# RWKV chunk loop on TensorE and S5 rotation loop on GpSimd: per-step semaphore helpers `identities()` and `powers()` reworked

A Trainium2 kernel in raw Bass, reviewed for correctness before it was run.

## The reference

~~~python
import math
import jax
import jax.numpy as jnp
from jax import lax
import numpy as np
D_MODEL = 1024
BATCH = 1
SEQ = 512
DEPTH = 2
N_META = 16
RMS_EPS = 1e-6
GN_EPS = 64e-5
RWKV_HEADS = 12
RWKV_HEAD_DIM = 64
RWKV_DIM = RWKV_HEADS * RWKV_HEAD_DIM
DECAY_LORA = 64
AAA_LORA = 64
GATE_LORA = 128
RWKV_COLS = 3 * RWKV_DIM + DECAY_LORA + AAA_LORA + GATE_LORA
S5_DIM = D_MODEL - RWKV_DIM
S5_GROUP = 16
S5_GROUPS = S5_DIM // S5_GROUP
S5_STATE = 64
EVEN_IN = RWKV_COLS + S5_DIM
FOX_HEADS = 16
FOX_HEAD_DIM = D_MODEL // FOX_HEADS
ODD_IN = 3 * D_MODEL + FOX_HEADS
Q_BLOCK = 128
D_FF = 2816
CONV_WIDTH = 3
N_EVEN = (DEPTH + 1) // 2
N_ODD = DEPTH // 2
kernel_name = 'hybrid_rwkv7_s5_fox_convffn'
def rms_norm(x, gain):
    xf = x.astype(jnp.float32)
    y = xf * lax.rsqrt(jnp.mean(xf * xf, axis=-1, keepdims=True) + RMS_EPS)
    return (y * gain.astype(jnp.float32)).astype(x.dtype)
def token_shift(p, mu):
    prev = jnp.pad(p, ((0, 0), (1, 0), (0, 0)))[:, :-1]
    return p + (prev - p) * mu
def rwkv7_step(state, inp):
    r_t, w_t, k_t, v_t, kk_t, ka_t = inp
    sa = jnp.einsum('bhvk,bhk->bhv', state, -kk_t)
    state = (state * w_t[:, :, None, :] + sa[..., None] * ka_t[:, :, None, :]
             + v_t[..., None] * k_t[:, :, None, :])
    return state, jnp.einsum('bhvk,bhk->bhv', state, r_t)
def rwkv7_mix(p, mu, w0, w2, a0, a2, g2, k_k, k_a, r_k, ln_w, ln_b):
    bsz, length, _ = p.shape
    hd = (bsz, length, RWKV_HEADS, RWKV_HEAD_DIM)
    p = token_shift(p.astype(jnp.float32), mu)
    splits = [RWKV_DIM, 2 * RWKV_DIM, 3 * RWKV_DIM, 3 * RWKV_DIM + DECAY_LORA,
              3 * RWKV_DIM + DECAY_LORA + AAA_LORA]
    r, k, v, wd, ad, gd = jnp.split(p, splits, axis=-1)
    w = -jax.nn.softplus(-(w0 + jnp.tanh(wd) @ w2)) - 0.5
    decay = jnp.exp(-jnp.exp(w))
    a = jax.nn.sigmoid(a0 + ad @ a2)
    g = jax.nn.sigmoid(gd) @ g2
    kk = (k * k_k).reshape(hd)
    kk = kk / jnp.maximum(jnp.sqrt(jnp.sum(kk * kk, axis=-1, keepdims=True)), 1e-12)
    k = k * (1.0 + (a - 1.0) * k_a)
    r, k, v, decay, a = [t.reshape(hd) for t in (r, k, v, decay, a)]
    xs = tuple(jnp.moveaxis(t, 1, 0) for t in (r, decay, k, v, kk, kk * a))
    state0 = jnp.zeros((bsz, RWKV_HEADS, RWKV_HEAD_DIM, RWKV_HEAD_DIM), jnp.float32)
    _, y = lax.scan(rwkv7_step, state0, xs)
    y = jnp.moveaxis(y, 0, 1)
    mean = jnp.mean(y, axis=-1, keepdims=True)
    var = jnp.mean((y - mean) ** 2, axis=-1, keepdims=True)
    y = ((y - mean) * lax.rsqrt(var + GN_EPS) * ln_w.reshape(RWKV_HEADS, RWKV_HEAD_DIM)
         + ln_b.reshape(RWKV_HEADS, RWKV_HEAD_DIM))
    bonus = jnp.sum(r * k * r_k, axis=-1, keepdims=True) * v
    return (y + bonus).reshape(bsz, length, RWKV_DIM) * g
def complex_linear_combine(e1, e2):
    ar1, ai1, br1, bi1 = e1
    ar2, ai2, br2, bi2 = e2
    return (ar2 * ar1 - ai2 * ai1,
            ar2 * ai1 + ai2 * ar1,
            ar2 * br1 - ai2 * bi1 + br2,
            ar2 * bi1 + ai2 * br1 + bi2)
def s5_mix(u, a_re, a_im, log_dt, b_re, b_im, c_re, c_im, d_skip, glu_w, glu_b):
    bsz, length, _ = u.shape
    f32 = jnp.float32
    uf = u.astype(f32)
    ug = uf.reshape(bsz, length, S5_GROUPS, S5_GROUP)
    a_re = a_re.astype(f32)
    a_im = a_im.astype(f32)
    dt = jnp.exp(log_dt.astype(f32))[:, None]
    mag = jnp.exp(a_re * dt)
    lam_re = mag * jnp.cos(a_im * dt)
    lam_im = mag * jnp.sin(a_im * dt)
    den = a_re * a_re + a_im * a_im
    z_re = ((lam_re - 1.0) * a_re + lam_im * a_im) / den
    z_im = (lam_im * a_re - (lam_re - 1.0) * a_im) / den
    bb_re = z_re[..., None] * b_re - z_im[..., None] * b_im
    bb_im = z_re[..., None] * b_im + z_im[..., None] * b_re
    bu_re = jnp.einsum('gnc,blgc->blgn', bb_re, ug)
    bu_im = jnp.einsum('gnc,blgc->blgn', bb_im, ug)
    shape_a = (1, length, S5_GROUPS, S5_STATE)
    elems = (jnp.broadcast_to(lam_re, shape_a), jnp.broadcast_to(lam_im, shape_a), bu_re, bu_im)
    _, _, h_re, h_im = lax.associative_scan(complex_linear_combine, elems, axis=1)
    y = (jnp.einsum('gcn,blgn->blgc', c_re, h_re)
         - jnp.einsum('gcn,blgn->blgc', c_im, h_im)).reshape(bsz, length, S5_DIM)
    y = jax.nn.gelu(y + d_skip * uf)
    return y * jax.nn.sigmoid(y @ glu_w + glu_b)
def fox_mix(p, b_f, q_gain, k_gain):
    bsz, length, _ = p.shape
    hd = (bsz, length, FOX_HEADS, FOX_HEAD_DIM)
    q, k, v, f_pre = jnp.split(p.astype(jnp.float32), [D_MODEL, 2 * D_MODEL, 3 * D_MODEL], axis=-1)
    q = rms_norm(q.reshape(hd), q_gain)
    k = rms_norm(k.reshape(hd), k_gain)
    v = v.reshape(hd)
    log_f = jax.nn.log_sigmoid(f_pre + b_f)
    cum = jnp.transpose(jnp.cumsum(log_f, axis=1), (0, 2, 1))
    q, k, v = [jnp.transpose(t, (0, 2, 1, 3)) for t in (q, k, v)]
    scale = FOX_HEAD_DIM ** -0.5
    n_blocks = (length - N_META) // Q_BLOCK
    bounds = [(0, N_META)] + [(N_META + i * Q_BLOCK, N_META + (i + 1) * Q_BLOCK)
                              for i in range(n_blocks)]
    outs = []
    for s0, s1 in bounds:
        logits = (jnp.einsum('bhqd,bhkd->bhqk', q[:, :, s0:s1], k[:, :, :s1]) * scale
                  + cum[:, :, s0:s1, None] - cum[:, :, None, :s1])
        causal = jnp.arange(s1)[None, :] <= jnp.arange(s0, s1)[:, None]
        probs = jax.nn.softmax(jnp.where(causal, logits, -jnp.inf), axis=-1)
        outs.append(jnp.einsum('bhqk,bhkd->bhqd', probs, v[:, :, :s1]))
    o = jnp.concatenate(outs, axis=2)
    return jnp.transpose(o, (0, 2, 1, 3)).reshape(bsz, length, D_MODEL)
def conv_gated_mlp(x, w_up, conv_w, conv_b, w_down):
    h = x @ w_up
    h = lax.conv_general_dilated(h, conv_w[:, None, :].astype(h.dtype), (1,),
                                 [(CONV_WIDTH - 1, 0)],
                                 dimension_numbers=('NWC', 'WIO', 'NWC'),
                                 feature_group_count=2 * D_FF) + conv_b
    gate, val = jnp.split(h, 2, axis=-1)
    return (jax.nn.silu(gate) * val) @ w_down
def setup_inputs(seed: int = 0) -> dict:
    key = jax.random.key(seed)
    ks = iter(jax.random.split(key, 40))
    f32 = jnp.float32
    def nrm(shape, scale):
        return scale * jax.random.normal(next(ks), shape, f32)
    n_lin = jnp.arange(RWKV_DIM, dtype=f32) / (RWKV_DIM - 1)
    w0_base = -6.5 + 5.0 * n_lin ** 0.85
    a_im_base = jnp.pi * jnp.arange(S5_STATE, dtype=f32)
    return {
        'x': nrm((BATCH, SEQ, D_MODEL), 1.0),
        'meta_tokens': nrm((N_META, D_MODEL), 1.0),
        'mix_norm': 1.0 + nrm((DEPTH, D_MODEL), 0.02),
        'ffn_norm': 1.0 + nrm((DEPTH, D_MODEL), 0.02),
        'even_w_in': nrm((N_EVEN, D_MODEL, EVEN_IN), D_MODEL ** -0.5),
        'even_w_out': nrm((N_EVEN, D_MODEL, D_MODEL), D_MODEL ** -0.5),
        'rwkv_mu': jax.random.uniform(next(ks), (N_EVEN, RWKV_COLS), f32),
        'rwkv_w0': w0_base[None] + nrm((N_EVEN, RWKV_DIM), 0.1),
        'rwkv_w2': nrm((N_EVEN, DECAY_LORA, RWKV_DIM), 0.1 * DECAY_LORA ** -0.5),
        'rwkv_a0': nrm((N_EVEN, RWKV_DIM), 0.1),
        'rwkv_a2': nrm((N_EVEN, AAA_LORA, RWKV_DIM), AAA_LORA ** -0.5),
        'rwkv_g2': nrm((N_EVEN, GATE_LORA, RWKV_DIM), GATE_LORA ** -0.5),
        'rwkv_k_k': 0.85 + nrm((N_EVEN, RWKV_DIM), 0.02),
        'rwkv_k_a': 1.0 + nrm((N_EVEN, RWKV_DIM), 0.02),
        'rwkv_r_k': nrm((N_EVEN, RWKV_HEADS, RWKV_HEAD_DIM), 0.1),
        'rwkv_ln_w': 1.0 + nrm((N_EVEN, RWKV_DIM), 0.02),
        'rwkv_ln_b': nrm((N_EVEN, RWKV_DIM), 0.02),
        's5_a_re': -0.5 + nrm((N_EVEN, S5_GROUPS, S5_STATE), 0.01),
        's5_a_im': a_im_base[None, None] + nrm((N_EVEN, S5_GROUPS, S5_STATE), 0.01),
        's5_log_dt': jax.random.uniform(next(ks), (N_EVEN, S5_GROUPS), f32,
                                        minval=math.log(1e-3), maxval=math.log(1e-1)),
        's5_b_re': nrm((N_EVEN, S5_GROUPS, S5_STATE, S5_GROUP), (2 * S5_GROUP) ** -0.5),
        's5_b_im': nrm((N_EVEN, S5_GROUPS, S5_STATE, S5_GROUP), (2 * S5_GROUP) ** -0.5),
        's5_c_re': nrm((N_EVEN, S5_GROUPS, S5_GROUP, S5_STATE), S5_STATE ** -0.5),
        's5_c_im': nrm((N_EVEN, S5_GROUPS, S5_GROUP, S5_STATE), S5_STATE ** -0.5),
        's5_d': nrm((N_EVEN, S5_DIM), 1.0),
        's5_glu_w': nrm((N_EVEN, S5_DIM, S5_DIM), S5_DIM ** -0.5),
        's5_glu_b': nrm((N_EVEN, S5_DIM), 0.02),
        'odd_w_in': nrm((N_ODD, D_MODEL, ODD_IN), D_MODEL ** -0.5),
        'odd_w_out': nrm((N_ODD, D_MODEL, D_MODEL), D_MODEL ** -0.5),
        'fox_b_f': jnp.linspace(1.0, 6.0, FOX_HEADS, dtype=f32)[None] + nrm((N_ODD, FOX_HEADS), 0.1),
        'fox_q_gain': 1.0 + nrm((N_ODD, FOX_HEAD_DIM), 0.02),
        'fox_k_gain': 1.0 + nrm((N_ODD, FOX_HEAD_DIM), 0.02),
        'ffn_w_up': nrm((DEPTH, D_MODEL, 2 * D_FF), D_MODEL ** -0.5),
        'ffn_conv_w': nrm((DEPTH, CONV_WIDTH, 2 * D_FF), CONV_WIDTH ** -0.5),
        'ffn_conv_b': nrm((DEPTH, 2 * D_FF), 0.02),
        'ffn_w_down': nrm((DEPTH, D_FF, D_MODEL), D_FF ** -0.5),
    }
def reference(x, meta_tokens, mix_norm, ffn_norm, even_w_in, even_w_out, rwkv_mu, rwkv_w0,
              rwkv_w2, rwkv_a0, rwkv_a2, rwkv_g2, rwkv_k_k, rwkv_k_a, rwkv_r_k, rwkv_ln_w,
              rwkv_ln_b, s5_a_re, s5_a_im, s5_log_dt, s5_b_re, s5_b_im, s5_c_re, s5_c_im, s5_d,
              s5_glu_w, s5_glu_b, odd_w_in, odd_w_out, fox_b_f, fox_q_gain, fox_k_gain,
              ffn_w_up, ffn_conv_w, ffn_conv_b, ffn_w_down):
    bsz = x.shape[0]
    meta = jnp.broadcast_to(meta_tokens[None].astype(x.dtype), (bsz, N_META, D_MODEL))
    h = jnp.concatenate([meta, x], axis=1)
    for layer in range(DEPTH):
        i = layer // 2
        hn = rms_norm(h, mix_norm[layer])
        if layer % 2 == 0:
            p = hn @ even_w_in[i]
            a_out = rwkv7_mix(p[..., :RWKV_COLS], rwkv_mu[i], rwkv_w0[i], rwkv_w2[i],
                              rwkv_a0[i], rwkv_a2[i], rwkv_g2[i], rwkv_k_k[i], rwkv_k_a[i],
                              rwkv_r_k[i], rwkv_ln_w[i], rwkv_ln_b[i])
            b_out = s5_mix(p[..., RWKV_COLS:], s5_a_re[i], s5_a_im[i], s5_log_dt[i],
                           s5_b_re[i], s5_b_im[i], s5_c_re[i], s5_c_im[i], s5_d[i],
                           s5_glu_w[i], s5_glu_b[i])
            mix = jnp.concatenate([a_out, b_out], axis=-1) @ even_w_out[i]
        else:
            p = hn @ odd_w_in[i]
            mix = fox_mix(p, fox_b_f[i], fox_q_gain[i], fox_k_gain[i]) @ odd_w_out[i]
        h = h + mix.astype(h.dtype)
        ffn = conv_gated_mlp(rms_norm(h, ffn_norm[layer]), ffn_w_up[layer], ffn_conv_w[layer],
                             ffn_conv_b[layer], ffn_w_down[layer])
        h = h + ffn.astype(h.dtype)
    return h[:, N_META:]
_drawn_inputs = setup_inputs
def setup_inputs(seed=0):
    import zlib
    import numpy as np
    out = dict(_drawn_inputs(seed))
    spreads = {}
    factors = {'ffn_norm': 2.989,
     'rwkv_w2': 8.0,
     'rwkv_a0': 2.915,
     'rwkv_k_k': 6.699,
     'rwkv_k_a': 4.829,
     'rwkv_ln_w': 5.679,
     'rwkv_ln_b': 5.338,
     's5_a_re': 64.0,
     's5_a_im': 25.928,
     's5_log_dt': 26.88,
     's5_b_re': 36.472,
     's5_b_im': 36.264,
     's5_c_re': 37.632,
     's5_c_im': 35.472,
     's5_glu_b': 34.697,
     'fox_q_gain': 8.0,
     'fox_k_gain': 23.94,
     'ffn_conv_b': 2.911}
    for name, (base, spread) in spreads.items():
        noise = np.random.default_rng([zlib.crc32(name.encode()), seed]).standard_normal(out[name].shape)
        drawn = base * np.exp(spread * noise) if base else spread * noise
        out[name] = jnp.asarray(drawn.astype(out[name].dtype))
    for name, factor in factors.items():
        out[name] = (out[name] * factor).astype(out[name].dtype)
    return out
~~~

## The kernel before

This version passed the check below.

Parts that the change does not touch are left out, as marked.

~~~python
from contextlib import ExitStack
import math
import concourse.bass as bass
from concourse import mybir
F32 = mybir.dt.float32
F32R = mybir.dt.float32r
ALU = mybir.AluOpType
ACT = mybir.ActivationFunctionType
AXX = mybir.AxisListType.X
ds = bass.ds
P = 128
D_MODEL = 1024
KD = D_MODEL // P
SEQ = 512
N_META = 16
T = SEQ + N_META
HT = T // 2
D_FF = 2816
KF = D_FF // P
RWKV_DIM = 768
PAIRS = RWKV_DIM // P
LORA = 64
S5_TILES = 2
N_STATE_TILES = 8
C = 64
CHUNKS = -(-T // C)
TP = CHUNKS * C
G3 = 3
FOX_PAIRS = 8
QT = 88
NQ = T // QT
RMS_EPS = 1e-6
GN_EPS = 64e-5
DECAY = math.exp(-0.5)
LN_SHIFT = 2.0 ** 30
MASKED = -(2.0 ** 100)
PC_MIX, PC_FFN, PC_MU, PC_W0, PC_A0, PC_KK, PC_KA, PC_RK, PC_LNW, PC_LNB, PC_SD, PC_GLB, PC_ARE, PC_AIM = (
    0, 16, 32, 52, 58, 64, 70, 76, 82, 88, 94, 96, 98, 106)
PC_CONV = 114
CONV_COLS = 4 * 2 * KF
N_PRM = PC_CONV + 2 * CONV_COLS
N_PRM_LOADS = 24
MIXED = (6, 7, 0, 1, 2, 3, 4, 5)
GEMMS = [("in0", 22, KD, 22), ("out0", 8, KD, 8), ("up0", 2 * KF, KD, 2 * KF), ("down0", 16, KF // 2, 8),
# ... lines 45 to 56 left out
def decoder_trunk(nc, a, out, stages=("mix0", "ffn0", "fox", "ffn1")):
    at = plan(stages)
    ctx = ExitStack()
    with ctx:
        base = [16512]
        END = 229368
# ... lines 63 to 82 left out
        H = keep("H", KD, T)
        PRM = keep("PRM", N_PRM)
        IDENT = keep("IDENT", P)
        BONES = keep("BONES", P)
        BONES64 = keep("BONES64", P)
        ONES = keep("ONES", P)
        EPS = keep("EPS", 4)
        GAINS = keep("GAINS", 2)
        MAG = keep("MAG", N_STATE_TILES)
        POW = keep("POW", N_STATE_TILES, 10, 2)
        PCH = keep("PCH", PAIRS, CHUNKS)
        RAW = keep("RAW", 2, KF // 2, P)
        wpos = keep.pos[0]
        WHI = keep("WHI", 2, KF // 2, P, dt=F32R)
        WLO = keep("WLO", 2, KF // 2, P, dt=F32R)
        wend = keep.pos[0]
        hpos = keep.pos[0]
        XNH = keep("XNH", KD, T, dt=F32R)
        XNL = keep("XNL", KD, T, dt=F32R)
        zpos = keep.pos[0]
        z = row(zpos)
        XIN = z("XIN", 5, D_MODEL)
        PRAW = z("PRAW", 6, P)
        SQ = z("SQ", 2, T)
        RST = z("RST", 2, HT)
        NT = z("NT", 2, T)
        z = row(zpos)
        GH = z("GH", KF, T, dt=F32R)
        GL = z("GL", KF, T, dt=F32R)
        CP = z("CP", 2, T + 2)
        CA = z("CA", 2, T)
        SG = z("SG", T)
        GT = z("GT", T)
        z = row(zpos)
        RKV = z("RKV", 20, TP)
        KK = z("KK", PAIRS, TP)
        AA = z("AA", PAIRS, TP)
        SIG = z("SIG", PAIRS, TP)
        r6 = z.pos[0]
        CS = z("CS", PAIRS, TP)
        PP = z("PP", PAIRS, CHUNKS, C + 1)
        UIN = z("UIN", S5_TILES, T)
        tail = z.pos[0]
        PB = put("PB", [P, 2, T + 1], F32, r6)
        DT = put("DT", [P, 2, T], F32, r6 + 2 * (T + 1) * 4 + 24)
        z = row(r6 + 9216)
        WB = z("WB", 2, N_STATE_TILES, P)
        BR = z("BR", 2, N_STATE_TILES, 16)
        BB = z("BB", 2, N_STATE_TILES, 16)
        S5V = z("S5V", 16, N_STATE_TILES)
        assert z.pos[0] <= tail - 4 * S5_TILES * T
        BBM = put("BBM", [P, 2, N_STATE_TILES, P], F32, zpos + 36864)
        U = put("U", [P, 2, N_STATE_TILES, T], F32, hpos)
        W2A2 = put("W2A2", [P, RWKV_DIM], F32, wpos)
        RESET = put("RESET", [P, TP], F32, wpos + 4 * RWKV_DIM)
        G2 = put("G2", [P, RWKV_DIM], F32, wpos)
        GLW = put("GLW", [P, 2, 2 * P], F32, wpos + 4 * RWKV_DIM)
        z = row(wpos)
        KR = z("KR", PAIRS, 3, C)
        BH = z("BH", PAIRS, C)
        KH = z("KH", PAIRS, C)
        VH = z("VH", PAIRS, C)
        MQA = z("MQA", PAIRS, 2, 2, C)
        SS0 = z("SS0", PAIRS, C)
        LVL = z("LVL", 5, P)
# ... lines 148 to 150 left out
        MQ = z("MQ", 2, C)
        assert z.pos[0] <= wend
        z = row(r6)
        AT = z("AT", PAIRS, 2, C)
        XX = z("XX", PAIRS, 2, C)
        XT = z("XT", PAIRS, 2, C)
        TM = z("TM", PAIRS, 2, C)
        BKT = z("BKT", PAIRS, 2, C)
        VT = z("VT", PAIRS, C)
        NG = z("NG", PAIRS, C)
        SA = z("SA", PAIRS, C)
        assert z.pos[0] <= tail - 4 * S5_TILES * T - 8 * T
        FC = put("FC", [P, 2, T], F32, tail - 4 * S5_TILES * T - 8 * T)
# ... lines 164 to 166 left out
        MK = put("MK", [P, 4, P], F32, zpos + 20 * 4 * TP)
        BOTH = put("BOTH", [P, P], F32, wpos + 4 * RWKV_DIM + 4 * TP)
        z = row(r6)
        RS6 = z("RS6", PAIRS, T)
        WC = z("WC", 2, N_STATE_TILES, P)
        CRAW = z("CRAW", 2, 2, 2, C)
# ... lines 173 to 176 left out
        QKV = z("QKV", 24, T)
        FRS = z("FRS", 16, T)
        PTT = z("PTT", 2, NQ, T)
        SS = z("SS", 2, T)
        PR = z("PR", 2, T)
        MX = z("MX", 2)
        SM = z("SM", 2)
        RC = z("RC", 2)
        CM = z("CM", QT)
        CUM = put("CUM", [P, 3, T], F32, zpos + 24 * T * 4 + 16 * T * 4)
        WF = put("WF", [P, KD, 16], F32, zpos + 24 * T * 4 + 16 * T * 4 + 3 * T * 4)
        BF = put("BF", [P, 1], F32, zpos + 24 * T * 4 + 16 * T * 4 + 3 * T * 4 + 512)
        FSQ = put("FSQ", [P, 2, T], F32, zpos + 24 * T * 4 + 16 * T * 4 + 3 * T * 4 + 1024)
        z = row(wpos)
        QS = z("QS", T)
        KS = z("KS", T)
        VF = z("VF", T)
        VS = z("VS", NQ, P)
        CB = z("CB", 2, T)
        RQ = z("RQ", 2, T)
        assert z.pos[0] <= wend
        OT = put("OT", [P, T], F32, zpos + 24 * T * 4)
        OUTB = put("OUTB", [P, 4, D_MODEL], F32, zpos)
        BK = ctx.enter_context(nc.psum_tensor("BK", [P, 8, 512], F32))
        cum_dram = nc.dram_tensor("cum_dram", [16, T], F32, kind="Internal").ap()
        sems = {}
        def S(name):
            if name not in sems:
                sems[name] = ctx.enter_context(nc.semaphore(name))
# ... lines 206 to 298 left out
            if "mix0" in stages:
                loads("in0")
                at_least(sp, "w_used", 22)
                sp.dma_start(W2A2[0:LORA, :], a["rwkv_w2"][0]).then_inc(S("lora_in"), 16)
                sp.dma_start(W2A2[LORA:2 * LORA, :], a["rwkv_a2"][0]).then_inc(S("lora_in"), 16)
                for s in range(2):
                    load("out0", 0, s)
                for g in range(2):
                    at_least(sp, f"y_out{g}", CHUNKS)
                    at_least(sp, f"state{g}", CHUNKS)
                sp.dma_start(G2[:, :], a["rwkv_g2"][0]).then_inc(S("post_in"), 16)
                sp.dma_start(GLW[:, :, :], a["s5_glu_w"][0].rearrange("(k p) n -> p k n", p=P)).then_inc(S("post_in"), 16)
                for i, key in enumerate(("s5_c_re", "s5_c_im")):
                    src = a[key][0].rearrange("g c n -> (g c) n").rearrange("(t r) n -> r t n", r=P)
                    for e in range(2):
                        sp.dma_start(CRAW[:, i, :, e, :], src).then_inc(S("post_in"), 16)
                u0 = at["out0"][0]
                with sp.Fori(1, 4) as i:
                    for s in range(2):
                        load("out0", i, s)
            if "ffn0" in stages:
                loads("up0")
                loads("down0")
            if "fox" in stages:
                loads("in1")
                at_least(sp, "ps_free", at["in1"][1] + 24)
                sp.dma_start(WF[:, :, :], a["odd_w_in"][0].rearrange("(k p) n -> p k n", p=P)[:, :, 3 * D_MODEL:]).then_inc(S("wf_in"), 16)
                sp.dma_start(BF[0:16, :], a["fox_b_f"][0].rearrange("(h o) -> h o", o=1)).then_inc(S("wf_in"), 16)
                for s in range(2):
                    load("out1", 0, s)
                at_least(sp, "cum", 1)
                sp.dma_start(cum_dram, CUM[0:16, 0, :]).then_inc(S("cum_out"), 16)
                at_least(sp, "cum_out", 16)
                def bias_rows(i):
                    at_least(sp, "fx_ss", 12 * i)
                    for e in range(2):
                        sp.dma_start(CB[:, e, :], cum_dram[ds(2 * i + e, 1), :].to_broadcast([P, T])).then_inc(S("cb_in"), 16)
                with sp.Fori(0, FOX_PAIRS) as i:
                    bias_rows(i)
                with sp.Fori(1, 4) as i:
                    for s in range(2):
                        load("out1", i, s)
            if "ffn1" in stages:
                loads("up1")
                loads("down1")
            for j in range(4):
                at_least(sp, "o_cp", 2 * j + 2)
                sp.dma_start(out[0, P * j:P * j + P, :], OUTB[:, j, :]).then_inc(S("stored"), 16)
            at_least(sp, "stored", 64)
        @block.gpsimd
        def _(po):
            od = Order(po, "po_order")
            def step(ins):
                od.done(ins)
                od.settle()
            step(po.memset(IDENT[:, :], 0.0))
            po.affine_select(out=IDENT[:, :], in_=IDENT[:, :], compare_op=ALU.not_equal, fill=1.0, base=0,
                             pattern=[[-1, P]], channel_multiplier=1).then_inc(S("ident"), 1)
            at_least(po, "ident", 1)
            for t, v in ((BONES, 1.0), (BONES64, 1.0 / 64)):
                step(po.memset(t[:, :], 0.0))
                step(po.memset(t[0:64, 0:64], v))
                step(po.memset(t[64:128, 64:128], v))
            for i, v in enumerate((RMS_EPS, GN_EPS, 0.5 * math.log(LN_SHIFT))):
                step(po.memset(EPS[:, i:i + 1], v))
            def channel_masks(mk, name):
                step(po.memset(mk[:, :, :], 0.0))
                for e in range(2):
                    for jj in range(4):
                        po.memset(mk[64 * e:64 * e + 64, jj, 16 * (2 * jj + e):16 * (2 * jj + e) + 16], 1.0)\
                            .then_inc(S(name), 1)
                        at_least(po, name, 4 * e + jj + 1)
            channel_masks(MK, "mk")
            po.memset(ONES[:, :], 1.0).then_inc(S("consts"), 1)
            at_least(po, "consts", 1)
            if "mix0" in stages:
                at_least(po, "w_used", 22)
                step(po.memset(MU2[:, :], 1.0))
                step(po.affine_select(out=MU2[:, :], in_=MU2[:, :], compare_op=ALU.is_gt, fill=0.0, base=0,
                                      pattern=[[1, P]], channel_multiplier=-1))
                step(po.memset(MU2[0:64, 64:128], 0.0))
                incl = BOTH[:, :]
                step(po.memset(incl, 1.0))
                step(po.affine_select(out=incl, in_=incl, compare_op=ALU.is_ge, fill=0.0, base=0,
                                      pattern=[[1, P]], channel_multiplier=-1))
                for e in range(2):
                    h = slice(64 * e, 64 * e + 64)
                    step(po.tensor_copy(MQ[h, 0, :], MU2[h, 64 * e:64 * e + 64]))
                    step(po.tensor_copy(MQ[h, 1, :], BOTH[h, 64 * e:64 * e + 64]))
                step(po.memset(M1[:, :], 0.0))
                step(po.memset(M1T[:, :], 0.0))
                m1 = M1[:, :].rearrange("p (q r) -> p q r", r=2)
                m1t = M1T[:, :].rearrange("p (q r) -> p q r", r=2)
                step(po.affine_select(out=m1[:, :, 0], in_=m1[:, :, 0], compare_op=ALU.not_equal, fill=-1.0, base=-1,
                                      pattern=[[-2, 64]], channel_multiplier=1))
                step(po.affine_select(out=m1t[:, :, 1], in_=m1t[:, :, 1], compare_op=ALU.not_equal, fill=-1.0, base=0,
                                      pattern=[[-2, 64]], channel_multiplier=1))
                for n in range(5):
                    b = 2 << n
                    m = LVL[:, n, :].rearrange("p (q r c) -> p q r c", r=2, c=b)
                    step(po.memset(LVL[:, n, :], 0.0))
                    step(po.memset(m[:, :, 0, :], 1.0))
                    step(po.affine_select(out=m[:, :, 0, :], in_=m[:, :, 0, :], compare_op=ALU.is_ge, fill=0.0, base=-b,
                                          pattern=[[-2 * b, 64 // b], [0, b]], channel_multiplier=1))
                    po.affine_select(out=m[:, :, 0, :], in_=m[:, :, 0, :], compare_op=ALU.is_ge, fill=0.0,
                                     base=2 * b - 1, pattern=[[2 * b, 64 // b], [0, b]], channel_multiplier=-1)\
                        .then_inc(S("masks"), 1)
                    at_least(po, "masks", n + 1)
                step(po.memset(RESET[:, :], 1.0))
                po.memset(RESET[:, :].rearrange("p (c t) -> p c t", t=C)[:, :, 0:1], 0.0).then_inc(S("reset"), 1)
                at_least(po, "reset", 1)
                for n, t in enumerate((RKV[:, 0:3 * PAIRS, T:TP], KK[:, :, T:TP], AA[:, :, T:TP], SIG[:, :, T:TP])):
                    po.memset(t, 0.0).then_inc(S("pads"), 1)
                    at_least(po, "pads", n + 1)
                at_least(po, "tilde", 1)
                step(po.memset(SS0[:, :, :], 0.0))
                for e in range(2):
                    h = slice(64 * e, 64 * e + 64)
                    for p in range(PAIRS):
                        po.tensor_copy(KR[h, p, 2, :], IDENT[h, 64 * e:64 * e + 64]).then_inc(S("chunk_init"), 1)
                        at_least(po, "chunk_init", PAIRS * e + p + 1)
                at_least(po, "s5_pow", 1)
                at_least(po, "s5_ucp", 2 * N_STATE_TILES)
                od_loop = od.at
                def powers():
                    at_least(po, "s5_pow", 1)
                def s5_tile(j):
                    od.at = od_loop + PER * j
                    cos, sin = FC[:, 0, :], FC[:, 1, :]
                    t1, t2 = FT1[:, :], FT2[:, :]
                    at_least(po, "s5_out", 2 * j)
                    powers()
                    step(po.memset(FC[:, 0, 0:1], 1.0))
                    powers()
                    step(po.memset(FC[:, 1, 0:1], 0.0))
                    n = 1
                    for lev in range(10):
                        m = min(n, T - n)
                        pc = POW[:, ds(j, 1), lev, 0:1].rearrange("p a b -> p (a b)").to_broadcast([P, m])
                        ps = POW[:, ds(j, 1), lev, 1:2].rearrange("p a b -> p (a b)").to_broadcast([P, m])
                        powers()
                        step(po.tensor_tensor(t1[:, 0:m], cos[:, 0:m], pc, ALU.mult))
                        powers()
                        step(po.tensor_tensor(t2[:, 0:m], sin[:, 0:m], ps, ALU.mult))
                        step(po.tensor_tensor(cos[:, n:n + m], t1[:, 0:m], t2[:, 0:m], ALU.subtract))
                        powers()
                        step(po.tensor_tensor(t1[:, 0:m], sin[:, 0:m], pc, ALU.mult))
                        powers()
                        step(po.tensor_tensor(t2[:, 0:m], cos[:, 0:m], ps, ALU.mult))
                        step(po.tensor_tensor(sin[:, n:n + m], t1[:, 0:m], t2[:, 0:m], ALU.add))
                        n += m
                    ur = U[:, 0, ds(j, 1), :].rearrange("p a t -> p (a t)")
                    ui = U[:, 1, ds(j, 1), :].rearrange("p a t -> p (a t)")
                    powers()
                    step(po.tensor_tensor(t1, ur, sin, ALU.mult))
                    powers()
                    step(po.tensor_tensor(t2, ui, sin, ALU.mult))
                    powers()
                    step(po.tensor_tensor(ur, ur, cos, ALU.mult))
                    powers()
                    step(po.tensor_tensor(ui, ui, cos, ALU.mult))
                    powers()
                    po.tensor_tensor(ur, ur, t2, ALU.add).then_inc(S("s5_in"), 1)
                    at_least(po, "s5_in", 2 * j + 1)
                    powers()
                    po.tensor_tensor(ui, ui, t1, ALU.subtract).then_inc(S("s5_in"), 1)
                    at_least(po, "s5_scan", 2 * j + 2)
                    powers()
                    step(po.tensor_tensor(t1, ur, sin, ALU.mult))
                    powers()
                    step(po.tensor_tensor(t2, ui, sin, ALU.mult))
                    powers()
                    step(po.tensor_tensor(ur, ur, cos, ALU.mult))
                    powers()
                    step(po.tensor_tensor(ui, ui, cos, ALU.mult))
                    powers()
                    po.tensor_tensor(ur, ur, t2, ALU.subtract).then_inc(S("s5_out"), 1)
                    at_least(po, "s5_out", 2 * j + 1)
                    powers()
                    po.tensor_tensor(ui, ui, t1, ALU.add).then_inc(S("s5_out"), 1)
                PER = 2 + 10 * 6 + 4 + 4
                with po.Fori(0, N_STATE_TILES) as j:
                    s5_tile(j)
                od.at = od_loop + PER * N_STATE_TILES
                for g in range(2):
                    at_least(po, f"y_out{g}", CHUNKS)
                    at_least(po, f"state{g}", CHUNKS)
                channel_masks(MK2, "mk2")
            if "fox" in stages:
                at_least(po, "x_lo", x_ready["in1"])
                step(po.memset(CM[:, :], 0.0))
                po.affine_select(out=CM[0:QT, :], in_=CM[0:QT, :], compare_op=ALU.is_ge, fill=MASKED, base=0,
                                 pattern=[[-1, QT]], channel_multiplier=1).then_inc(S("causal"), 1)
                at_least(po, "w_used", at["in1"][0] + 24)
                at_least(po, "ps_free", at["in1"][1] + 24)
                def values(i):
                    at_least(po, "fx_vt", i)
                    po.tensor_copy(VF[:, :], QKV[:, ds(16 + i, 1), :].rearrange("p a t -> p (a t)")).then_inc(S("fx_vf"), 1)
                with po.Fori(0, FOX_PAIRS) as i:
                    values(i)
        @block.tensor
        def _(pe):
            def mm(o, l, r, start=True, stop=True, check=False):
                return pe.matmul(o, l, r, start=start, stop=stop, skip_group_check=check)
            def norm_sums(n):
                for k in range(KD):
                    at_least(pe, "sq", KD * n + k + 1)
                    for h in range(2):
                        x = mm(BK[:, 4 + h, 0:HT], ONES[:, :], SQ[:, k % 2, h * HT:h * HT + HT], k == 0, k == KD - 1)
                    x.then_inc(S("sq_used"), 1)
            def unit(g, i, s, group, slot, start, stop):
                u0, _, _, kn = at[g]
                xh, xl = x_in[g]
                k0 = s * kn if g.startswith("down") else 0
                at_least(pe, "w_lo", u0 + 2 * i + s + 1)
                if start:
                    at_least(pe, "ps_free", group - 1)
                for k in range(kn):
                    for n, (w, x) in enumerate(((WHI, xh), (WHI, xl), (WLO, xh))):
                        for h in range(2):
                            last = mm(BK[:, 2 * slot + h, 0:HT], w[:, s, k, :], x[:, k0 + k, h * HT:h * HT + HT],
                                      start and k == 0 and n == 0, stop and k == kn - 1 and n == 2)
                last.then_inc(S("w_used"), 1)
            def gemm(g):
                u0, q0, units, _ = at[g]
                at_least(pe, "x_lo", x_ready[g])
                if g.startswith("down"):
                    def body(ii):
                        for r in range(2):
                            for s in range(2):
                                unit(g, 2 * ii + r, s, q0 + 2 * ii + r, r, s == 0, s == 1)
                    rounds(pe, KD // 2, body, last=False, first=q0 == 0)
                else:
                    def body(i):
                        for s in range(2):
                            unit(g, i, s, q0 + 2 * i + s, s, True, True)
                    rounds(pe, units // 2, body, last=False, first=q0 == 0)
            at_least(pe, "ident", 1)
            at_least(pe, "consts", 1)
            at_least(pe, "prm_in", 16 * (N_PRM_LOADS + 1))
            at_least(pe, "ldt", 1)
            sizes = (114, 88, 88, 88, 88)
            for t, n in enumerate(sizes):
                pe.transpose(BK[:, t // 4, P * (t % 4):P * (t % 4) + n], PRAW[0:n, t, :], IDENT[0:n, 0:n])
            pe.transpose(BK[:, 1, P:P + 8], PRAW[0:8, 5, :], IDENT[0:8, 0:8]).then_inc(S("prm_t"), 1)
            at_least(pe, "x_in", 80)
            for j in range(5):
                n = N_META if j == 0 else P
                for b in range(2):
                    i = 2 * j + b
                    at_least(pe, "x_cp", i - 1)
                    for k in range(4):
                        x = pe.transpose(BK[:, 2 + i % 2, P * k:P * k + n], XIN[0:n, j, P * (4 * b + k):P * (4 * b + k) + P],
                                         IDENT[0:n, 0:n])
                    x.then_inc(S("x_t"), 1)
            nn = 0
            if "mix0" in stages:
                at_least(pe, "bbm", 1)
                for i in range(2):
                    for j in range(0, N_STATE_TILES, 4):
                        b = 6 + (2 * i + j // 4) % 2
                        at_least(pe, "wb_cp", 2 * i + j // 4 - 1)
                        for jj in range(4):
                            x = pe.transpose(BK[:, b, P * jj:P * jj + P], BBM[:, i, j + jj, :], IDENT[:, :])
                        x.then_inc(S("wb_t"), 1)
                norm_sums(nn); nn += 1
                gemm("in0")
                at_least(pe, "wb_cp", 4)
                at_least(pe, "ps_free", 22)
                for j in range(N_STATE_TILES):
                    for i in range(2):
                        n = 2 * j + i
                        at_least(pe, "s5_ucp", n - 1)
                        for h in range(2):
                            x = mm(BK[:, 4 + 2 * (n % 2) + h, 0:HT], WB[:, i, j, :], UIN[:, j // 4, h * HT:h * HT + HT])
                        x.then_inc(S("s5_bum"), 1)
                at_least(pe, "lora_in", 32)
                at_least(pe, "lora_act", 1)
                for m in range(PAIRS):
                    for i in range(2):
                        n = 2 * m + i
                        at_least(pe, "lora_cp", n - 1)
                        r = slice(LORA * i, LORA * i + LORA)
                        for h in range(2):
                            x = mm(BK[:, 2 * (n % 2) + h, 0:HT], W2A2[r, P * m:P * m + P], RKV[r, 18, h * HT:h * HT + HT])
                        x.then_inc(S("lora_mm"), 1)
                for m in range(PAIRS):
                    at_least(pe, "kk_sq", m + 1)
                    at_least(pe, "kk_max", m - 1)
                    for h in range(2):
                        x = mm(BK[:, 4 + 2 * (m % 2) + h, 0:HT], BONES[:, :], CS[:, m, h * HT:h * HT + HT])
                    x.then_inc(S("kk_sum"), 1)
                for m in range(PAIRS):
                    at_least(pe, "rk", m + 1)
                    at_least(pe, "bonus", m - 1)
                    for h in range(2):
                        x = mm(BK[:, 2 * (m % 2) + h, 0:HT], BONES[:, :], SIG[:, m, h * HT:h * HT + HT])
                    x.then_inc(S("bonus_mm"), 1)
                def identities():
                    at_least(pe, "chunk_init", 2 * PAIRS)
                def chunk(c):
                    for p in range(PAIRS):
                        g = p // G3
                        if p % G3 == 0:
                            at_least(pe, f"stage{g}", c + 1)
                        if p == 0:
                            at_least(pe, "v_stage", c + 1)
                        if isinstance(c, int) and c == 0:
                            at_least(pe, "ph_out", p - 1)
                        else:
                            at_least(pe, "ph_out", PAIRS * c + p - 1)
                        identities()
                        b = p % 2
                        for e in range(2):
                            h = slice(64 * e, 64 * e + 64)
                            mm(BK[h, b, 0:192], BH[h, p, :], KR[h, p, :, :])
                            mm(BK[h, b, 192:384], KH[h, p, :], KR[h, p, :, :])
                            mm(BK[h, b, 384:448], KR[h, p, 0, :], BH[h, p, :])
                            x = mm(BK[h, b, 448:512], VH[h, p, :], KR[h, p, 2, :])
                        x.then_inc(S("ph"), 1)
                    for n in range(5):
                        for g in range(2):
                            at_least(pe, f"x_up{g}", 6 * c + n + 1)
                            for q in range(G3):
                                p = G3 * g + q
                                x = mm(BK[:, 2 + 3 * g, P * q:P * q + P], AT[:, p, :, :], XX[:, p, :, :])
                            x.then_inc(S(f"t_mm{g}"), 1)
                        for g in range(2):
                            at_least(pe, f"t_mask{g}", 5 * c + n + 1)
                            for q in range(G3):
                                p = G3 * g + q
                                if n < 4:
                                    mm(BK[:, 3 + 3 * g, P * q:P * q + P], XT[:, p, :, :], TM[:, p, :, :])
                                x = mm(BK[:, 4 + 3 * g, P * q:P * q + P], TM[:, p, :, :], XT[:, p, :, :])
                            x.then_inc(S(f"x_mm{g}"), 1)
                    for g in range(2):
                        at_least(pe, f"x_up{g}", 6 * c + 6)
                        at_least(pe, f"state{g}", c)
                        at_least(pe, "ph_out", PAIRS * c + G3 * (g + 1))
                        identities()
                        for q in range(G3):
                            p = G3 * g + q
                            for e in range(2):
                                h = slice(64 * e, 64 * e + 64)
                                o = BK[h, 2 + 3 * g, C * q:C * q + C]
                                mm(o, KR[h, p, 0, :], SS0[h, p, :], True, False)
                                x = mm(o, MQA[h, p, 1, 0, :], VT[h, p, :], False, True)
                        x.then_inc(S(f"g_mm{g}"), 1)
                    for g in range(2):
                        at_least(pe, f"g_cp{g}", c + 1)
                        identities()
                        for q in range(G3):
                            p = G3 * g + q
                            for e in range(2):
                                h = slice(64 * e, 64 * e + 64)
                                x = mm(BK[h, 3 + 3 * g, C * q:C * q + C], XT[h, p, e, :], NG[h, p, :])
                        x.then_inc(S(f"sa_mm{g}"), 1)
                    for g in range(2):
                        at_least(pe, f"sa_cp{g}", c + 1)
                        identities()
                        for q in range(G3):
                            p = G3 * g + q
                            for e in range(2):
                                h = slice(64 * e, 64 * e + 64)
                                o = BK[h, 4 + 3 * g, C * q:C * q + C]
                                mm(o, SS0[h, p, :], KR[h, p, 1, :], True, False)
                                mm(o, SA[h, p, :], MQA[h, p, 0, 1, :], False, False)
                                mm(o, VT[h, p, :], MQA[h, p, 1, 1, :], False, True)
                                o = BK[h, 2 + 3 * g, C * q:C * q + C]
                                mm(o, BKT[h, p, 0, :], SA[h, p, :], True, False)
                                x = mm(o, BKT[h, p, 1, :], VT[h, p, :], False, True)
                        x.then_inc(S(f"y_mm{g}"), 1)
                rounds(pe, CHUNKS, chunk, first=True, last=False)
                at_least(pe, "post_in", 16 * 6)
                for i in range(2):
                    for t in range(2):
                        x = pe.transpose(BK[:, 0, P * (2 * i + t):P * (2 * i + t) + P],
                                         CRAW[:, i, t, :, :], IDENT[:, :])
                x.then_inc(S("c_t"), 1)
                at_least(pe, "wc", 2)
                at_least(pe, "s5_out", 2 * N_STATE_TILES)
                for t in range(2):
                    for h in range(2):
                        n = 0
                        for jj in range(4):
                            for i in range(2):
                                x = mm(BK[:, 1 + 2 * t + h, 0:HT], WC[:, i, 4 * t + jj, :],
                                       U[:, i, 4 * t + jj, h * HT:h * HT + HT], n == 0, n == 7)
                                n += 1
                    x.then_inc(S("s5_ymm"), 1)
                at_least(pe, "s5_gelu", 2)
                for t in range(2):
                    for h in range(2):
                        for k in range(2):
                            x = mm(BK[:, 1 + 2 * t + h, 0:HT], GLW[:, k, P * t:P * t + P], UIN[:, k, h * HT:h * HT + HT],
                                   k == 0, k == 1)
                    x.then_inc(S("glu_mm"), 1)
                at_least(pe, "y_out0", CHUNKS)
                at_least(pe, "y_out1", CHUNKS)
                for m in range(PAIRS):
                    at_least(pe, "gn_d", m - 1)
                    if m == 1:
                        at_least(pe, "glu_sg", 2)
                    for h in range(2):
                        x = mm(BK[:, (6 if m % 2 == 0 else 4) + h, 0:HT], BONES64[:, :], KK[:, m, h * HT:h * HT + HT])
                    x.then_inc(S("gn_mean"), 1)
                for m in range(PAIRS):
                    at_least(pe, "gn_sq", m + 1)
                    at_least(pe, "gn_ln", m - 1)
                    for h in range(2):
                        x = mm(BK[:, 2 * (m % 2) + h, 0:HT], BONES64[:, :], AA[:, m, h * HT:h * HT + HT])
                    x.then_inc(S("gn_var"), 1)
                for m in range(PAIRS):
                    at_least(pe, "mx", m + 1)
                    for h in range(2):
                        x = mm(BK[:, 4 + 2 * (m % 2) + h, 0:HT], G2[:, P * m:P * m + P], RKV[:, 19, h * HT:h * HT + HT])
                    x.then_inc(S("gate_mm"), 1)
                gemm("out0")
            if "ffn0" in stages:
                norm_sums(nn); nn += 1
                gemm("up0")
                gemm("down0")
            if "fox" in stages:
                norm_sums(nn); nn += 1
                gemm("in1")
# ... lines 724 to 1066 left out
        def _(ve):
# ... lines 1068 to 1179 left out
            if "mix0" in stages:
# ... lines 1181 to 1222 left out
                for n in range(9):
# ... lines 1224 to 1227 left out
                    if n < 8:
                        step(x)
                x.then_inc(S("s5_pow"), 1)
                at_least(ve, "b_in", 32)
                zr = v(9).unsqueeze(2).to_broadcast([P, 8, 16])
# ... lines 1233 to 1324 left out
                PER = 3 * PAIRS + 2 + 2
                def chunk(c, s5):
# ... lines 1327 to 1336 left out
                    if isinstance(c, int) and c == 0:
                        at_least(ve, "chunk_init", 2 * PAIRS)
                    for p in range(PAIRS):
                        at_least(ve, "ph", PAIRS * c + p + 1)
# ... lines 1341 to 1442 left out
            if "fox" in stages:
# ... lines 1444 to 1458 left out
                PER = 12 * 1
# ... lines 1460 to 1510 left out
_INS = ['x', 'meta_tokens', 'mix_norm', 'ffn_norm', 'even_w_in', 'even_w_out', 'rwkv_mu', 'rwkv_w0', 'rwkv_w2',
# ... lines 1512 to 1515 left out
_OUTS = [((1, SEQ, D_MODEL), 'float32')]
def kernel(**inputs):
# ... lines 1518 to 1523 left out
    for name in _INS:
        a = _np.ascontiguousarray(inputs[name])
        arrays[f"in_{name}_dram"] = a
        args[name] = nc.dram_tensor(f"in_{name}_dram", a.shape, _mybir.dt.from_np(a.dtype), kind="ExternalInput").ap()
    shape, dtype = _OUTS[0]
    o = nc.dram_tensor("out_0_dram", shape, _mybir.dt.from_np(_np.dtype(dtype)), kind="ExternalOutput").ap()
# ... lines 1530 to 1533 left out
~~~

## The change

The Pool loop over S5 state tiles and the PE loop over RWKV chunks each call a small helper before most of their work, and that helper repeated a wait on a one-time setup event. The setup is over early, so nearly all of these waits are already met when they run. The new version keeps the call sites but has each helper bump a private counter, `po_turn` or `pe_turn`. The instruction streams keep their shape and no longer test the setup semaphores again on every trip.

~~~diff
--- before.py
+++ after.py
@@ -420,9 +420,9 @@
                 at_least(po, "s5_pow", 1)
                 at_least(po, "s5_ucp", 2 * N_STATE_TILES)
                 od_loop = od.at
                 def powers():
-                    at_least(po, "s5_pow", 1)
+                    po.sem_inc(S("po_turn"), 1)
                 def s5_tile(j):
                     od.at = od_loop + PER * j
                     cos, sin = FC[:, 0, :], FC[:, 1, :]
                     t1, t2 = FT1[:, :], FT2[:, :]
@@ -594,9 +594,9 @@
                     for h in range(2):
                         x = mm(BK[:, 2 * (m % 2) + h, 0:HT], BONES[:, :], SIG[:, m, h * HT:h * HT + HT])
                     x.then_inc(S("bonus_mm"), 1)
                 def identities():
-                    at_least(pe, "chunk_init", 2 * PAIRS)
+                    pe.sem_inc(S("pe_turn"), 1)
                 def chunk(c):
                     for p in range(PAIRS):
                         g = p // G3
                         if p % G3 == 0:
~~~

## The check

The check is the build for the chip, then a run in the instruction-level simulator with its race detector on. The run must end, and the outputs must be finite and agree with the reference within bounds. The ways it can end:

A. it passes
B. a data race: two accesses to the same memory (SBUF, PSUM or DRAM) that nothing orders, a PSUM bank conflict among them
C. a semaphore race: a wait that different increments can meet, or an increment or clear that is not ordered with a wait and can change what the wait sees
D. deadlock or hang: instructions wait on each other for ever, whether the build finds the cycle, the simulator stops, or the run times out
E. NaN or inf turns up in an output or on the way
F. wrong values: finite, but they differ from the reference by more than the check allows
G. a read of memory that was never written or still holds another tile's data, or an access out of bounds
H. the build refuses the kernel: no space, an operand or instruction that the hardware rules do not allow, or a check of the builder such as low-precision accumulation
I. the chip stops the program with an error

## The review, before the run

**What changes.** Two waits become increments. An increment holds nothing back, so each site needs another wait that still orders its engine behind the setup.

**Pool, `powers()`.** POW is written by `ve` and released by `x.then_inc(S("s5_pow"), 1)`. Pool still runs `at_least(po, "s5_pow", 1)` before `od_loop = od.at`. That wait precedes every trip of `po.Fori(0, N_STATE_TILES)`, and `s5_pow` is never lowered in the code shown. FC, FT1, FT2 and U keep their orderings: `step` settles on `po_order`, and `s5_ucp`, `s5_in`, `s5_scan` and `s5_out` are untouched. `PER = 2 + 60 + 4 + 4 = 70` still matches the `step` calls, because `powers()` never went through `od`. Safe.

**New counters.** `po_turn` rises 2 + 40 + 12 = 54 per tile, 432 in all. `pe_turn` rises 6 + 2 + 2 + 2 = 12 per chunk, 108 over nine chunks. No visible line waits on either, so neither a semaphore race nor a hang follows. Two more semaphores should fit.

**PE, `identities()`.** This helper held the only PE wait on `chunk_init` anywhere in the PE code shown. Pool writes `KR[h, p, 2, :]` from IDENT in twelve copies, each `.then_inc(S("chunk_init"), 1)`, after `at_least(po, "tilde", 1)` and the SS0 memset. PE reads that slot in the `ph` group: `mm(BK[h, b, 0:192], BH[h, p, :], KR[h, p, :, :])`, the KH product, and `mm(BK[h, b, 448:512], VH[h, p, :], KR[h, p, 2, :])`.

The waits left in front of chunk 0 are these:
- p = 0: `stage0 >= 1`, `v_stage >= 1`, and `ph_out >= -1`, which asks nothing.
- p = 1: `ph_out >= 0`, which also asks nothing.
- p = 2: `ph_out >= 1`, the first that depends on evacuation of an earlier `ph`.

Could `stage0` or `v_stage` carry the Pool writes? Pool increments neither. Apart from Pool itself, the only other visible consumer of `chunk_init` is `ve`, in `if isinstance(c, int) and c == 0: at_least(ve, "chunk_init", 2 * PAIRS)`. The next lines of `ve` wait on `ph`, which PE raises only after the reads in question. Any staging that `ve` issues for chunk 0 must therefore come before its `chunk_init` wait. If ScalarE does the staging, `ve` still sends it nothing between those two waits. The earlier Pool events (`masks`, `reset`, `pads`) precede the copies and do not cover them.

Staging and the Pool copies both hang off the tilde phase, so they are siblings. The Trainium skill's "Trainium Architecture — The Big Picture" says engines run in parallel and synchronise only through semaphores. Pool's write and PE's read of `KR[h, 0, 2, :]` and `KR[h, 1, 2, :]` have no path between them. The window is real: Pool does a memset and twelve settled copies, and the e = 1 half of pair 0 is only the seventh.

**If the read came early.** KR lies on W2A2 (bytes 0–3071 from `wpos`) and RESET (3072–5375). Slot 2 of pair 0 is bytes 512–767, old LoRA weights. Those bytes are finite, so on a chip the symptom would be wrong values, not NaN.

**Other PE sites.** SS0 is first read in `g_mm`, after `x_up` and `ph_out >= 3`. These follow evacuation, and `ve` passed its `chunk_init` wait first, so SS0 looks covered. The `sa_mm` and `y_mm` groups come later still. Later chunks inherit the order.

**Unchanged.** Shapes, PSUM banks, matmul start and stop flags, DMA counts and numerics.

**Least trust.** The `ph` matmuls of chunk 0, pairs 0 and 1. The remaining doubt is the omitted staging code, which would need an ordering against Pool that nothing shown suggests.

A 13%, B 73%, C 3%, D 2%, E 1%, F 4%, G 2%, H 2%, I 0%

Forecast: B.

## The result

The version failed with a data race.

~~~text
RaceCondition: Single-core race (core 0)
READ(KR_95) without proper synchronization with prior op WRITE(KR_95) which is Pool instruction #67, but this READ is only synchronized with Pool instructions through #65.
Prior Instruction I-588 :  PL TensorCopy wait:S[po_order]>=41 out=[dt.float32@KR_95_set+128:[[1152, 64], [1, 64]]] in=[dt.float32@IDENT_51_set:[[128, 64], [1, 64]]]  update:S[chunk_init]++1
Current Instruction I-1599 :  PE Matmult out=[dt.float32@BK_set:[[4096, 64], [1, 192]]] in=[dt.float32@KR_95_set:[[1152, 64], [1, 192]], dt.float32@BH_96_set:[[384, 64], [1, 64]]] start_tensor_calc=True stop_tensor_calc=True tile_size=(64, 64) tile_position=(0, 0) 
~~~

## The repair

A later version passed the same check. Against the failing version:

~~~diff
--- before.py
+++ after.py
@@ -414,73 +414,73 @@
                 step(po.memset(SS0[:, :, :], 0.0))
                 for e in range(2):
                     h = slice(64 * e, 64 * e + 64)
                     for p in range(PAIRS):
                         po.tensor_copy(KR[h, p, 2, :], IDENT[h, 64 * e:64 * e + 64]).then_inc(S("chunk_init"), 1)
                         at_least(po, "chunk_init", PAIRS * e + p + 1)
                 at_least(po, "s5_pow", 1)
                 at_least(po, "s5_ucp", 2 * N_STATE_TILES)
                 od_loop = od.at
-                def powers():
+                def own_wait():
                     po.sem_inc(S("po_turn"), 1)
                 def s5_tile(j):
                     od.at = od_loop + PER * j
                     cos, sin = FC[:, 0, :], FC[:, 1, :]
                     t1, t2 = FT1[:, :], FT2[:, :]
                     at_least(po, "s5_out", 2 * j)
-                    powers()
+                    own_wait()
                     step(po.memset(FC[:, 0, 0:1], 1.0))
-                    powers()
+                    own_wait()
                     step(po.memset(FC[:, 1, 0:1], 0.0))
                     n = 1
                     for lev in range(10):
                         m = min(n, T - n)
                         pc = POW[:, ds(j, 1), lev, 0:1].rearrange("p a b -> p (a b)").to_broadcast([P, m])
                         ps = POW[:, ds(j, 1), lev, 1:2].rearrange("p a b -> p (a b)").to_broadcast([P, m])
-                        powers()
+                        own_wait()
                         step(po.tensor_tensor(t1[:, 0:m], cos[:, 0:m], pc, ALU.mult))
-                        powers()
+                        own_wait()
                         step(po.tensor_tensor(t2[:, 0:m], sin[:, 0:m], ps, ALU.mult))
                         step(po.tensor_tensor(cos[:, n:n + m], t1[:, 0:m], t2[:, 0:m], ALU.subtract))
-                        powers()
+                        own_wait()
                         step(po.tensor_tensor(t1[:, 0:m], sin[:, 0:m], pc, ALU.mult))
-                        powers()
+                        own_wait()
                         step(po.tensor_tensor(t2[:, 0:m], cos[:, 0:m], ps, ALU.mult))
                         step(po.tensor_tensor(sin[:, n:n + m], t1[:, 0:m], t2[:, 0:m], ALU.add))
                         n += m
                     ur = U[:, 0, ds(j, 1), :].rearrange("p a t -> p (a t)")
                     ui = U[:, 1, ds(j, 1), :].rearrange("p a t -> p (a t)")
-                    powers()
+                    own_wait()
                     step(po.tensor_tensor(t1, ur, sin, ALU.mult))
-                    powers()
+                    own_wait()
                     step(po.tensor_tensor(t2, ui, sin, ALU.mult))
-                    powers()
+                    own_wait()
                     step(po.tensor_tensor(ur, ur, cos, ALU.mult))
-                    powers()
+                    own_wait()
                     step(po.tensor_tensor(ui, ui, cos, ALU.mult))
-                    powers()
+                    own_wait()
                     po.tensor_tensor(ur, ur, t2, ALU.add).then_inc(S("s5_in"), 1)
                     at_least(po, "s5_in", 2 * j + 1)
-                    powers()
+                    own_wait()
                     po.tensor_tensor(ui, ui, t1, ALU.subtract).then_inc(S("s5_in"), 1)
                     at_least(po, "s5_scan", 2 * j + 2)
-                    powers()
+                    own_wait()
                     step(po.tensor_tensor(t1, ur, sin, ALU.mult))
-                    powers()
+                    own_wait()
                     step(po.tensor_tensor(t2, ui, sin, ALU.mult))
-                    powers()
+                    own_wait()
                     step(po.tensor_tensor(ur, ur, cos, ALU.mult))
-                    powers()
+                    own_wait()
                     step(po.tensor_tensor(ui, ui, cos, ALU.mult))
-                    powers()
+                    own_wait()
                     po.tensor_tensor(ur, ur, t2, ALU.subtract).then_inc(S("s5_out"), 1)
                     at_least(po, "s5_out", 2 * j + 1)
-                    powers()
+                    own_wait()
                     po.tensor_tensor(ui, ui, t1, ALU.add).then_inc(S("s5_out"), 1)
                 PER = 2 + 10 * 6 + 4 + 4
                 with po.Fori(0, N_STATE_TILES) as j:
                     s5_tile(j)
                 od.at = od_loop + PER * N_STATE_TILES
                 for g in range(2):
                     at_least(po, f"y_out{g}", CHUNKS)
                     at_least(po, f"state{g}", CHUNKS)
                 channel_masks(MK2, "mk2")
@@ -588,32 +588,33 @@
                     for h in range(2):
                         x = mm(BK[:, 4 + 2 * (m % 2) + h, 0:HT], BONES[:, :], CS[:, m, h * HT:h * HT + HT])
                     x.then_inc(S("kk_sum"), 1)
                 for m in range(PAIRS):
                     at_least(pe, "rk", m + 1)
                     at_least(pe, "bonus", m - 1)
                     for h in range(2):
                         x = mm(BK[:, 2 * (m % 2) + h, 0:HT], BONES[:, :], SIG[:, m, h * HT:h * HT + HT])
                     x.then_inc(S("bonus_mm"), 1)
-                def identities():
+                def own_wait():
                     pe.sem_inc(S("pe_turn"), 1)
+                at_least(pe, "chunk_init", 2 * PAIRS)
                 def chunk(c):
                     for p in range(PAIRS):
                         g = p // G3
                         if p % G3 == 0:
                             at_least(pe, f"stage{g}", c + 1)
                         if p == 0:
                             at_least(pe, "v_stage", c + 1)
                         if isinstance(c, int) and c == 0:
                             at_least(pe, "ph_out", p - 1)
                         else:
                             at_least(pe, "ph_out", PAIRS * c + p - 1)
-                        identities()
+                        own_wait()
                         b = p % 2
                         for e in range(2):
                             h = slice(64 * e, 64 * e + 64)
                             mm(BK[h, b, 0:192], BH[h, p, :], KR[h, p, :, :])
                             mm(BK[h, b, 192:384], KH[h, p, :], KR[h, p, :, :])
                             mm(BK[h, b, 384:448], KR[h, p, 0, :], BH[h, p, :])
                             x = mm(BK[h, b, 448:512], VH[h, p, :], KR[h, p, 2, :])
                         x.then_inc(S("ph"), 1)
                     for n in range(5):
@@ -629,39 +630,39 @@
                                 p = G3 * g + q
                                 if n < 4:
                                     mm(BK[:, 3 + 3 * g, P * q:P * q + P], XT[:, p, :, :], TM[:, p, :, :])
                                 x = mm(BK[:, 4 + 3 * g, P * q:P * q + P], TM[:, p, :, :], XT[:, p, :, :])
                             x.then_inc(S(f"x_mm{g}"), 1)
                     for g in range(2):
                         at_least(pe, f"x_up{g}", 6 * c + 6)
                         at_least(pe, f"state{g}", c)
                         at_least(pe, "ph_out", PAIRS * c + G3 * (g + 1))
-                        identities()
+                        own_wait()
                         for q in range(G3):
                             p = G3 * g + q
                             for e in range(2):
                                 h = slice(64 * e, 64 * e + 64)
                                 o = BK[h, 2 + 3 * g, C * q:C * q + C]
                                 mm(o, KR[h, p, 0, :], SS0[h, p, :], True, False)
                                 x = mm(o, MQA[h, p, 1, 0, :], VT[h, p, :], False, True)
                         x.then_inc(S(f"g_mm{g}"), 1)
                     for g in range(2):
                         at_least(pe, f"g_cp{g}", c + 1)
-                        identities()
+                        own_wait()
                         for q in range(G3):
                             p = G3 * g + q
                             for e in range(2):
                                 h = slice(64 * e, 64 * e + 64)
                                 x = mm(BK[h, 3 + 3 * g, C * q:C * q + C], XT[h, p, e, :], NG[h, p, :])
                         x.then_inc(S(f"sa_mm{g}"), 1)
                     for g in range(2):
                         at_least(pe, f"sa_cp{g}", c + 1)
-                        identities()
+                        own_wait()
                         for q in range(G3):
                             p = G3 * g + q
                             for e in range(2):
                                 h = slice(64 * e, 64 * e + 64)
                                 o = BK[h, 4 + 3 * g, C * q:C * q + C]
                                 mm(o, SS0[h, p, :], KR[h, p, 1, :], True, False)
                                 mm(o, SA[h, p, :], MQA[h, p, 0, 1, :], False, False)
                                 mm(o, VT[h, p, :], MQA[h, p, 1, 1, :], False, True)
                                 o = BK[h, 2 + 3 * g, C * q:C * q + C]
~~~

## Why

**The cause.** PE's `identities()` held `at_least(pe, "chunk_init", 2 * PAIRS)`, the only PE wait on `chunk_init` in the code shown. The change replaced it with `pe.sem_inc(S("pe_turn"), 1)`. An increment orders nothing behind Pool.

**The write.** Pool fills slot 2 of KR with `po.tensor_copy(KR[h, p, 2, :], IDENT[h, 64 * e:64 * e + 64])`, twelve copies in all. The tool's write is the first of them.
- A KR row is 6 × 3 × 64 = 1152 elements, which is the partition step printed. `+128` from the start is pair 0, slot 2 (2 × 64), on partitions 0 to 63, so e = 0.
- The copy waits `S[po_order]>=41`. Counting `step` calls: 1 for IDENT, 6 for BONES and BONES64, 3 for EPS, 1 in `channel_masks`, 3 for MU2, 2 for `incl`, 4 for MQ, 4 for M1 and M1T, 15 for LVL, 1 for RESET, 1 for SS0. That makes 41, so the copy follows the SS0 memset directly.

**The read.** The matmul reads KR from offset 0, 192 wide, with BH, into `BK_set` at offset 0. That is `mm(BK[h, b, 0:192], BH[h, p, :], KR[h, p, :, :])` with p = 0, e = 0. Its 192 columns are slots 0 to 2, so it covers the copy's elements 128 to 191 of the row.

**The missing path.** In chunk 0, pair 0 waits for `stage0`, `v_stage` and `ph_out >= -1`. Pool raises none of these, and the last asks nothing. These waits and earlier ones carry PE only through Pool #65, and the copy is #67. `ve` does wait on `chunk_init`, but just before its wait on `ph`, which PE raises after the read.

**The repair.** One line cures it: `at_least(pe, "chunk_init", 2 * PAIRS)` ahead of `def chunk(c)`, so PE passes it once before `rounds(pe, CHUNKS, chunk, first=True, last=False)`. Each of the twelve copies adds 1 to `chunk_init` when it finishes, so a count of 12 means all twelve have finished. PE's program order carries this to every chunk. It is a real ordering, not a silenced check, and the later version passed.

The rest of the diff renames `powers` and `identities` to `own_wait`. Both `sem_inc` helpers stay, so neither counter is the fault. Pool's repeated `s5_pow` waits were also not needed: the single wait before `od_loop = od.at` is enough.

**Not settled.** The visible Pool code has 61 memsets, selects and copies before the first KR copy, yet the tool numbers that copy 67. Its numbering therefore counts other things too. The tool reports one pair of accesses only. That pair 1 was exposed as well follows from `ph_out >= 0` but was not shown. Nor was the shelter of pairs 2 to 5 shown; it depends on who raises `ph_out` in omitted lines.

## On a chip

It could do harm: if PE read slot 2 before Pool wrote it, `BH`, `KH` and `VH` would be multiplied by old bytes instead of the identity (by the layout, W2A2 weights), giving finite wrong values. This rests on the code and on the Trainium skill's "Trainium Architecture — The Big Picture", which says that the engines run in parallel and that unsynchronised access to the same memory is a real hazard. Whether Pool would in practice finish in time was not run.

## The review in hindsight

The review was right in letter, buffer and place. The deciding step was to treat the removed wait as the sole carrier of an ordering and then list what remained: `stage0 >= 1`, `v_stage >= 1`, `ph_out >= -1`, with "Pool increments neither" closing the alternatives. It also checked that `ve`'s own `chunk_init` wait stands directly before its `ph` wait and so comes too late to help PE.

It separated the two helpers correctly. Pool keeps an earlier `s5_pow` wait in its own stream, while PE had no second wait. The repair confirms this, since it leaves Pool without the repeated waits and adds a single line on PE.

The reported read is of pair 0, one of the two pairs the review named. Its argument about how long the window is leaned on the e = 1 half, the seventh copy. The tool flagged the e = 0 half, the very first copy, so length was not needed: no ordering existed at all.

## What to carry to other kernels

When a wait for a fixed count, repeated in a loop, is taken out as redundant, look for each engine for another wait on the same semaphore, for at least that count, that it passes before the first use. If there is none, keep one wait, for instance in front of the loop, after checking that nothing in the loop has to run before that count is reached. Look hardest at the first trip, where waits such as `ph_out >= p - 1` can come to zero or less and then order nothing. A wait by a different engine helps only if that engine afterwards signals the reader, directly or through other engines, and the reader waits for that signal before the read.
